# A change to a kernel

A Trainium2 kernel in raw Bass. Each change is traced through the code before it is run; then its result is given, and at the end why.

## The inputs

From the reference program:

~~~python
D_MODEL = 1024
BATCH = 1
SEQ = 256
DEPTH = 1
N_META = 16
CHUNK = 128
PAD_FRONT = CHUNK - N_META
D_MIX = D_MODEL
RET_HEADS = 4
RET_DK = D_MIX // 2 // RET_HEADS
RET_DV = D_MIX // 2 // RET_HEADS
MLSTM_HEADS = 4
MLSTM_DH = D_MIX // 2 // MLSTM_HEADS
CONV_K = 5
N_EXPERTS = 16
EC_CAPACITY = 2
D_FF = 128 * ((8 * D_MODEL // 3 + 127) // 128)
ROPE_BASE = 10000.0
EPS = 1e-6
NEG = -1e30
RET_QK = RET_HEADS * RET_DK
RET_V = RET_HEADS * RET_DV
ML_W = MLSTM_HEADS * MLSTM_DH
N_GATES = 4 * MLSTM_HEADS
PROJ_SIZES = (RET_QK, RET_QK, RET_V, RET_V, ML_W, ML_W, ML_W, ML_W, N_GATES)
PROJ_COLS = sum(PROJ_SIZES)
SPLIT_AT = tuple(int(s) for s in np.cumsum(PROJ_SIZES)[:-1])
DEPTH_2 = 2
N_EVEN = (DEPTH_2 + 1) // 2
N_ODD = DEPTH_2 // 2
NEG_INF = -1e30
Q_BLOCK = 128
FOX_WIDTH = D_MODEL // 2
FOX_HEAD_DIM = 64
FOX_HEADS = FOX_WIDTH // FOX_HEAD_DIM
SC_WIDTH = D_MODEL - FOX_WIDTH
SC_GROUPS = SC_WIDTH // 64
SC_K = 3
LRU_WIDTH = D_MODEL
LRU_BW = 256
RG_CONV_K = 4
def setup_inputs(seed=0):
    out = dict(first_inputs(seed))
    for name, value in second_inputs(seed + 1).items():
        if name != "x":
            out[name + "_2"] = value
    return out
def setup_inputs(seed=0):
    import zlib
    import numpy as np
    out = dict(_drawn_inputs(seed))
    spreads = {}
    factors = {'conv_b': 4.062,
     'g_mix_post_2': 2.719,
     'g_cross_pre_2': 3.533,
     'g_cross_post_2': 3.046,
     'g_ffn_pre_2': 2.792,
     'g_ffn_post_2': 4.259,
     'c_conv_b_2': 4.679,
     'c_b_a_2': 60.135,
     'c_b_i_2': 23.503}
    for name, (base, spread) in spreads.items():
        noise = np.random.default_rng([zlib.crc32(name.encode()), seed]).standard_normal(out[name].shape)
        drawn = base * np.exp(spread * noise) if base else spread * noise
        out[name] = jnp.asarray(drawn.astype(out[name].dtype))
    for name, factor in factors.items():
        out[name] = (out[name] * factor).astype(out[name].dtype)
    return out
~~~

## The kernel

This version passes the check below. Parts that the changes do not touch are left out, as marked.

~~~python
from contextlib import ExitStack
import numpy as np
import concourse.bass as bass
from concourse import mybir
P = 128
F32 = mybir.dt.float32
F32R = mybir.dt.float32r
U32 = mybir.dt.uint32
ALU = mybir.AluOpType
ACT = mybir.ActivationFunctionType
AX = mybir.AxisListType
D = 1024
KT = D // P
SEQ = 256
META = 16
T = META + SEQ
TT = (T + P - 1) // P
ROWS = [min(P, T - P * i) for i in range(TT)]
H = 4
# ... lines 20 to 27 left out
SLOTS = 11
SLOT = KT * 256
# ... lines 30 to 52 left out
def constants():
# ... lines 54 to 62 left out
    half = 64
# ... lines 64 to 67 left out
    rot = np.zeros((P, P), f)
# ... lines 69 to 91 left out
def build(nc, t, out, upto=99):
    with ExitStack() as ctx:
# ... lines 94 to 99 left out
        def S(name):
            if name not in sems:
                sems[name] = ctx.enter_context(nc.semaphore(name))
            return sems[name]
        bank = [ctx.enter_context(nc.psum_tensor(f"bank{i}", [P, 512], F32)) for i in range(8)]
        W = sb("weight_ring", SLOTS * SLOT)
# ... lines 106 to 108 left out
        SQ = sb("squares", KT * T)
# ... lines 110 to 118 left out
        def vec(name, i):
            tile, at, n = VEC_AT[name]
            return VC[:, tile * P + at + i:tile * P + at + i + 1]
# ... lines 122 to 128 left out
        def tiles(ap, n):
            return ap.rearrange("p (t n) -> p t n", t=n)
# ... lines 131 to 138 left out
        smax = small[:, 96:104]
# ... lines 140 to 146 left out
        uT = z(KT * T)
        QKP = z(8 * (T + 2 * PAD))
        NUM = QKP[:, 0:8 * T]
        QK = z(8 * T)
        mvT, moT, rqT, rkT, rvT, rgT = (z(H * T) for _ in range(6))
# ... lines 152 to 158 left out
        rot = z(P)
# ... lines 160 to 166 left out
        ret_rstd = QK[:, H * T:2 * H * T]
        HM = mvT
        RET = rvT
# ... lines 170 to 182 left out
        u2 = uT
# ... lines 184 to 188 left out
        ys = SQ[:, 0:512]
        Se = SQ[:, 512:512 + T]
# ... lines 191 to 200 left out
        fox_e = [cz(512), cz(512)]
        fox_nm = SQ[:, 0:512]
        fox_pt = [cz(512), cz(512)]
        fox_bar = SQ[:, 1280:1792]
        frow, frow2, frow3 = SQ[:, 512:768], SQ[:, 768:1024], SQ[:, 1024:1280]
# ... lines 206 to 220 left out
        A_CHUNKS = [("w_in", c) for c in (8, 9, 10, 11, 12, 13, 0, 1, 2, 3, 4, 5, 14, 15, 6, 7)]
        A_CHUNKS += [("w_out", c) for c in range(4)]
        NA = len(A_CHUNKS)
        C_CHUNKS = []
        for L in range(2):
            if L == 0:
                C_CHUNKS += [("ab", c) for c in range(12)]
# ... lines 228 to 235 left out
        A_USES = [len([k for k in range(NA) if k % SLOTS == s]) for s in range(SLOTS)]
        B_USES = [3 * EXP if s < ESLOTS else 0 for s in range(SLOTS)]
        def landed(s):
            return S(f"ring_landed{s}")
        class Projections:
            def __init__(self):
                self.entries = []
                self.taken = {"act": 0, "dve": 0}
                self.last = {}
            def add(self, bank_no, taker):
                before = self.last.get(bank_no)
                self.entries.append((bank_no, taker, before))
                self.taken[taker] += 1
                self.last[bank_no] = (taker, self.taken[taker])
# ... lines 250 to 256 stand in the diff
                if L == 0:
                    for k in range(12):
                        C["ab", k] = pj.add(k % 4, "act")
                    for k in range(4):
                        C["mix_out", 0, k] = pj.add(k % 4, "act")
                else:
                    for k in range(5):
                        C["c_in", k] = pj.add(k % 4, "act")
                    for k in range(8):
                        C["c_gates", k] = pj.add(k % 4, "act")
                    for k in range(5, 8):
                        C["c_in", k] = pj.add(k % 4, "act")
                    for k in range(4):
                        C["mix_out", 1, k] = pj.add(k % 4, "act")
                for k in range(4):
                    C["xq", L, k] = pj.add(k % 4, "act")
                for k in range(4):
                    C["xo", L, k] = pj.add(k % 4, "act")
                for k in range(FT // 2):
                    C["gate", L, k] = pj.add((2 * k) % 4, "dve")
                    C["up", L, k] = pj.add((2 * k + 1) % 4, "dve")
                for k in range(4):
                    C["down", L, k] = pj.add(k, "act")
        chunk_used = []
        for name, c in C_CHUNKS:
            L = int(name[-1]) if name[-1].isdigit() else None
            if name == "ab":
                entry = C["ab", c]
            elif name in ("ab_out", "c_out"):
                entry = C["mix_out", 0 if name == "ab_out" else 1, c]
            elif name == "c_in":
                entry = C["c_in", (c + 4) % 8]
            elif name in ("c_a", "c_i"):
                entry = C["c_gates", 3 if name == "c_a" else 7]
# ... lines 291 to 293 left out
            elif name[:-1] == "down":
                entry = C["down", L, 3]
            else:
                entry = C[name[:-1], L, c]
            chunk_used.append((S("proj_ready"), entry + 1))
        c_index = {key: k for k, key in enumerate(C_CHUNKS)}
# ... lines 300 to 303 left out
        def raw_slot(k):
            return W[:, (k % CSLOTS) * SLOT:(k % CSLOTS + 1) * SLOT]
        highs = rounded("weights_high_ring", "weight_ring", CSLOTS * SLOT, PSLOTS * SLOT)
        lows = rounded("weights_low_ring", "weight_ring", (CSLOTS + PSLOTS) * SLOT, PSLOTS * SLOT)
        x_high = rounded("input_high", "weight_ring", (CSLOTS + 2 * PSLOTS) * SLOT, SLOT)
        x_low = rounded("input_low", "squares", 0, SLOT)
        def part(ring, n):
            return ring[:, (n % PSLOTS) * SLOT:(n % PSLOTS + 1) * SLOT]
        def chunk_landed(eng, key):
            k = c_index[key]
# ... lines 314 to 316 left out
        def taken_after(who, k):
            return sum(1 for e in pj.entries[:k + 1] if e[1] == who)
        def pe_bank_free(pe, k):
            before = pj.entries[k][2]
            if before:
                pe.wait_ge(S(f"proj_taken_{before[0]}"), before[1])
        def proj_ready(eng, k):
            eng.wait_ge(S("proj_ready"), k + 1)
# ... lines 325 to 329 left out
        def _(sp):
# ... lines 331 to 348 left out
            for k, (name, c) in enumerate(A_CHUNKS):
                if k >= SLOTS:
                    sp.wait_ge(S("proj_ready"), 2 * (k - SLOTS + 1))
                src = w_in if name == "w_in" else w_out
                sp.dma_start(tiles(W[:, (k % SLOTS) * SLOT:(k % SLOTS + 1) * SLOT], KT),
                             src[:, :, 256 * c:256 * c + 256]).then_inc(landed(k % SLOTS), 16)
# ... lines 355 to 390 left out
            for s in range(ESLOTS):
                sp.wait_ge(S("proj_ready"), 2 * last_a_use(s))
                gate_load(0, s)
            sp.wait_ge(S("proj_ready"), 2 * NA)
# ... lines 395 to 446 left out
        def _(pool):
# ... lines 448 to 451 left out
            for name, dst in (("cos", cosT), ("sin", sinT), ("rot", rot)):
                pool.dma_start(dst, t[name]).then_inc(S("rotary_landed"), 16)
# ... lines 454 to 469 left out
            pool.wait_ge(S("proj_ready"), 2 * NA)
# ... lines 471 to 496 left out
        def _(pe):
            norms = [0]
            def norm_part(q, width):
                pe.wait_ge(S("norm_squares"), 4 * norms[0] + q + 1)
                sq = tiles(SQ[:, 0:KT * width], KT)
                for i in (2 * q, 2 * q + 1):
                    last = pe.matmul(bank[7][:, 0:width], ones[:], sq[:, i, :], start=(i == 0), stop=(i == KT - 1))
                if q == 3:
                    last.then_inc(S("norm_sum"), 1)
                    norms[0] += 1
            def norm_sum(width):
                for q in range(4):
                    norm_part(q, width)
            def column_tile(k, slot, off, moving, width, at=0, kt=KT, wait=True, done=True, fresh=None):
                if wait:
                    pe_bank_free(pe, k)
                w = tiles(W[:, slot * SLOT:(slot + 1) * SLOT], kt)
                for i in range(kt):
                    if fresh is not None:
                        pe.wait_ge(S("norm_out"), fresh + i + 1)
                    last = pe.matmul(bank[pj.entries[k][0]][:, at:at + width], w[:, i, off:off + P], moving[:, i, :],
                                     start=(i == 0), stop=(i == kt - 1))
                if done:
                    last.then_inc(S("proj_ready"), 1)
                return last
            def chunk_a(k):
                pe.wait_ge(landed(k % SLOTS), 16 * (k // SLOTS + 1))
# ... lines 524 to 538 left out
            norm_sum(T)
            u3 = tiles(uT, KT)
# ... lines 541 to 543 left out
            for g in range(2):
                for i in range(KT):
                    last = pe.matmul(bank[4 + g][0:8, 0:T], gw[:, i, 8 * g:8 * g + 8], u3[:, i, :],
# ... lines 547 to 551 left out
            def project_tile(n):
                k = n // 2
                if n % 2 == 0:
                    chunk_a(k)
                column_tile(A_FIRST[n], k % SLOTS, P * (n % 2), u3, T)
            def project_a(first, last_chunk):
                for n in range(2 * first, 2 * last_chunk):
                    project_tile(n)
            project_a(0, 6)
# ... lines 561 to 563 left out
                    for h in range(H):
                        last = pe.transpose(bank[dst_bank + j][0:ROWS[j], P * h:P * h + P],
                                            s3[:, h, P * j:P * j + ROWS[j]], ident[:])
                    last.then_inc(S("values_ready"), 1)
# ... lines 568 to 585 stand in the diff
            last.then_inc(S("acol_ready"), 1)
            qk = tiles(QK, 8)
            mv3 = tiles(mv, TT)
            def scores(q, k, gate, sem):
# ... lines 590 to 593 left out
            def stab(n):
                h, d = n // 2, n % 2
                r = 4 * d + h
                if n == 0:
                    pe.wait_ge(S("rotary_taken"), 2 * H)
# ... lines 599 to 601 left out
                pe.matmul(bank[7][:, 0:T], pick[0:8, P * r:P * r + P], sf[0:8, :], start=True, stop=True)\
                    .then_inc(S("stab_bcast"), 1)
            def span(d, j):
                return (P * j, T) if d == 0 else (0, min(T, P * (j + 1)))
            pe.wait_ge(S("acol_taken"), 1)
            pe.wait_ge(S("tables_landed"), 7 * 16)
            stab(0)
            scores(qk[:, 0, :], qk[:, H, :], (S("qk_ready"), 8), "m_scores")
            for n in range(8):
                h, d = n // 2, n % 2
                r = 4 * d + h
                if n + 1 < 8:
                    stab(n + 1)
                project_tile(24 + n)
                pt = tiles(SQ[:, (n % 2) * 816:(n % 2 + 1) * 816], TT)
# ... lines 617 to 644 left out
            def head_variance(sq, first_bank, n):
                sq3 = tiles(sq, H)
                pe.wait_ge(S("hn_squares"), n + 1)
                for h in range(H):
                    last = pe.matmul(bank[first_bank + h][:, 0:T], ones[:], sq3[:, h, :], start=True, stop=True)
                last.then_inc(S("hn_var"), 1)
            rq3, rk3, rv3 = tiles(rqT, H), tiles(rkT, H), tiles(rv, TT)
            pe.wait_ge(S("rot_out"), 8)
            pe.wait_ge(S("args_ready"), 8)
            for h in range(H):
                scores(rq3[:, h, :], rk3[:, h, :], (S("m_probs"), 8) if h == 0 else (S("r_probs"), h), "r_scores")
                if h == 0:
                    pe.wait_ge(S("hm_ready"), 1)
                    pe.wait_ge(S("proj_taken_act"), 32)
                    head_mean(HM, 0)
                if h == 2:
                    head_variance(hm_squares, 0, 0)
                pt = tiles(SQ[:, (h % 2) * 816:(h % 2 + 1) * 816], TT)
                pe.wait_ge(S("r_probs"), h + 1)
                if h:
                    pe.wait_ge(S("ret_taken"), h)
                for j in range(TT):
                    last = pe.matmul(bank[7][:, 0:T], rv3[0:ROWS[j], j, P * h:P * h + P], pt[0:ROWS[j], j, :],
                                     start=(j == 0), stop=(j == TT - 1))
# ... lines 669 to 683 stand in the diff
            u23 = tiles(u2, KT)
            for j in range(TT):
                for i in range(KT):
                    last = pe.matmul(bank[4][0:ROWS[j], 16 * j:16 * j + 16], u23[:, i, P * j:P * j + ROWS[j]], rw[:, i, :],
# ... lines 688 to 690 left out
            for n in range(2 * TT):
                j, half = n // 2, n % 2
                b = [0, 1, 2, 3, 5, 6][n]
                for i in range(4):
                    last = pe.transpose(bank[b][0:ROWS[j], P * i:P * i + P], u23[:, 4 * half + i, P * j:P * j + ROWS[j]], ident[:])
# ... lines 696 to 711 left out
            norm_sum(256)
# ... lines 713 to 726 left out
            def hidden(e, first_bank, sem, use):
                for s in range(ESLOTS):
# ... lines 729 to 731 left out
                    w = W[:, s * DFF:(s + 1) * DFF].rearrange("p (f j) -> p f j", j=FT)
                    for c, (lo, hi) in enumerate(HCHUNKS):
                        for half in range(2):
                            last = pe.matmul(bank[first_bank + c][MPAD * half:MPAD * half + MPAD, 0:(hi - lo) * HF],
                                             xs3[:, s, :], w[:, lo:hi, HF * half:HF * half + HF],
# ... lines 737 to 753 left out
            with pe.Fori(0, EXP) as e:
# ... lines 755 to 776 left out
                for j in range(FT):
# ... lines 778 to 783 left out
                    for half in range(2):
                        last = pe.matmul(bank[6][MPAD * half:MPAD * half + MPAD, :], hidT[:, at:at + MPAD],
                                         W[:, j * D + 512 * half:j * D + 512 * half + 512],
# ... lines 787 to 793 left out
            pe.wait_ge(S("scatter_taken"), 8 * (EXP + 1))
            norm_sum(256)
            hn3 = tiles(hN, KT)
            outs = [8 * 5]
            def norm_done():
                outs[0] += 8
                pe.wait_ge(S("norm_out"), outs[0])
            def pair(key, entry, moving, fresh=False):
                s = chunk_landed(pe, key)
                pe_bank_free(pe, entry)
                for half in range(2):
                    last = column_tile(entry, s, P * half, moving, 256, at=256 * half, wait=False, done=False,
                                       fresh=outs[0] - 8 if fresh and half == 0 else None)
                last.then_inc(S("proj_ready"), 1)
            def pre_normed():
                norm_sum(256)
                outs[0] += 8
            def post_normed(pairs):
                for k, one in enumerate(pairs):
                    one()
                    if k:
                        norm_part(k - 1, 256)
                norm_part(3, 256)
                outs[0] += 8
            def transpose_probs(n, e2, src, pairs):
# ... lines 819 to 821 left out
                for qi in range(2):
                    for m in range(2):
                        last = pe.transpose(bank[7][:, 256 * m + P * qi:256 * m + P * qi + P],
                                            src[:, 256 * qi + P * m:256 * qi + P * m + P], ident[:])
                last.then_inc(S("pt_ready"), 1)
            def split_landed(key):
                k = c_index[key]
# ... lines 829 to 840 left out
            def pair3(key, entry):
                high, low = (tiles(w, KT) for w in split_landed(key))
                xh, xl = tiles(x_high, KT), tiles(x_low, KT)
                pe_bank_free(pe, entry)
                for half in range(2):
                    c = slice(P * half, P * half + P)
                    last = three_passes(bank[pj.entries[entry][0]][:, 256 * half:256 * half + 256],
                                        [((high[:, i, c], low[:, i, c]), (xh[:, i, :], xl[:, i, :])) for i in range(KT)],
                                        True, True)
                last.then_inc(S("proj_ready"), 1)
            att = [0]
            for L in range(2):
                pre_normed()
                if L == 0:
# ... lines 855 to 857 left out
                    for i in range(KT):
                        last = pe.matmul(bank[6][0:8, 0:256], fw[:, i, :], hn3[:, i, :], start=(i == 0), stop=(i == KT - 1))
                    last.then_inc(S("fox_logits"), 1)
                    for k in range(4):
                        pair(("ab", k), C["ab", k], hn3)
                    for k in (4, 5):
                        s = chunk_landed(pe, ("ab", k))
                        pe_bank_free(pe, C["ab", k])
                        w = tiles(W[:, s * SLOT:(s + 1) * SLOT], KT)
                        for m in range(2):
                            for i in range(KT):
                                last = pe.matmul(bank[k % 4][:, 256 * m:256 * m + 256], hn3[:, i, P * m:P * m + P], w[:, i, :],
                                                 start=(i == 0), stop=(i == KT - 1))
                        last.then_inc(S("proj_ready"), 1)
                    q3, k3, v3 = tiles(fq, 4), tiles(fk, 4), fv
                    def fox_scores(n):
# ... lines 874 to 876 left out
                        for qi in range(2):
                            pe.matmul(bank[5][:, 256 * qi:256 * qi + 256], q3[r:r + 64, n // 2, P * qi:P * qi + P],
# ... lines 879 to 881 left out
                    pe.wait_ge(S("proj_taken_act"), taken_after("act", C["ab", 5]))
                    pe.wait_ge(S("fox_row_ready"), 1)
                    pe.wait_ge(S("fox_tables"), 32)
                    fox_scores(0)
                    for n in range(8):
                        if n < 7:
                            fox_scores(n + 1)
                        if n < 6:
                            pair(("ab", 6 + n), C["ab", 6 + n], hn3)
                        transpose_probs(n, None, fox_e[n % 2], None)
                        pe.wait_ge(S("pt_taken"), n + 1)
                        if n and n % 2 == 0:
                            pe.wait_ge(S("att_out_taken"), n // 2)
                        r = 64 * (n % 2)
                        for m in range(2):
                            at = 512 * (n // 4) + 256 * m + 64 * (n % 4)
                            last = pe.matmul(bank[4][r:r + 64, 0:256], v3[:, at:at + 64], fox_pt[n % 2][:, 256 * m:256 * m + 256],
# ... lines 899 to 902 left out
                else:
                    for k in range(5):
                        pair(("c_in", (k + 4) % 8), C["c_in", k], hn3, k == 0)
                    lu3 = tiles(lu, KT)
                    pe.wait_ge(S("lru_conv"), KT)
                    for k in range(8):
# ... lines 909 to 911 left out
                        w = tiles(W[:, s * SLOT:(s + 1) * SLOT], KT)
                        b = k % 4
                        pe_bank_free(pe, C["c_gates", k])
                        for half in range(2):
                            for i in range(2):
                                last = pe.matmul(bank[k % 4][:, 256 * half:256 * half + 256], w[:, 2 * b + i, P * half:P * half + P],
                                                 lu3[:, 2 * b + i, :], start=(i == 0), stop=(i == 1))
                        last.then_inc(S("proj_ready"), 1)
                    for k in range(5, 8):
                        pair(("c_in", (k + 4) % 8), C["c_in", k], hn3)
                    pe.wait_ge(S("mixed"), 3)
                y3 = tiles(yT, KT)
                post_normed([lambda k=k: pair(("ab_out" if L == 0 else "c_out", k), C["mix_out", L, k], y3)
                             for k in range(4)])
                pre_normed()
                for k in range(4):
                    pair((f"xq{L}", k), C["xq", L, k], hn3, k == 0)
                xq3 = tiles(xq, KT)
# ... lines 930 to 939 stand in the diff
                n0 = 8 + 4 * L
                cross_scores(n0)
                for n in range(n0, n0 + 4):
                    h = n % 4
                    if n < n0 + 3:
# ... lines 945 to 947 left out
                    if n == n0:
# ... lines 949 to 959 left out
                post_normed([lambda k=k: pair((f"xo{L}", k), C["xo", L, k], xo3) for k in range(4)])
                pre_normed()
                pair((f"gate{L}", 0), C["gate", L, 0], hn3, True)
# ... lines 963 to 968 left out
                for b in range(4):
                    pe_bank_free(pe, C["down", L, b])
                for c in range(FT // 2):
                    high, low = (tiles(w, 2) for w in split_landed((f"down{L}", c)))
                    pe.wait_ge(S("hidden_split"), L * (FT // 2) + c + 1)
                    for i in range(KT):
# ... lines 975 to 978 left out
                        if c == FT // 2 - 1 and i % 2 == 1:
                            last.then_inc(S("proj_ready"), 1)
                    if c < FT // 2 - 1:
                        last.then_inc(S("ffn_down_used"), 1)
                norm_sum(256)
# ... lines 984 to 986 left out
            for n in range(4):
                j, half = n // 2, n % 2
                for i in range(4):
                    last = pe.transpose(bank[n][:, P * i:P * i + P], x3[:, 4 * half + i, P * j:P * j + P], ident[:])
                last.then_inc(S("out_ready"), 1)
        @block.scalar
        def _(act):
            steps = [0]
            def after(ins):
                steps[0] += 1
                ins.then_inc(S("act_step"), 1)
                act.wait_ge(S("act_step"), steps[0])
# ... lines 999 to 1001 left out
            def squares_pair(q, src, width):
                act.activation(tiles(SQ[:, 0:KT * width], KT)[:, 2 * q:2 * q + 2, :], src, ACT.Square)\
# ... lines 1004 to 1009 left out
            def rstd(width):
                n = norms[0]
                norms[0] += 1
                act.wait_ge(S("norm_sum"), n + 1)
# ... lines 1014 to 1024 left out
            ht3, u3 = tiles(hT[:], KT), tiles(uT, KT)
# ... lines 1026 to 1055 left out
            def take(k, dst, func=ACT.Copy, scale=1.0, src=None):
                proj_ready(act, k)
                b = bank[pj.entries[k][0]]
                act.activation(dst, b[:, 0:T] if src is None else src(b), func, scale=scale)\
                   .then_inc(S("proj_taken_act"), 1)
            def values(dst, first, count):
                d3 = tiles(dst, TT)
                for j in range(TT):
                    act.wait_ge(S("values_ready"), count + j + 1)
                    act.activation(d3[0:ROWS[j], j, :], bank[4 + j][0:ROWS[j], :], ACT.Copy).then_inc(S("values_taken"), 1)
# ... lines 1066 to 1106 left out
            act.wait_ge(S("proj_taken_act"), 32)
            act.activation(QK[:, 0:H * T], rgT, ACT.Tanh, scale=0.5).then_inc(S("rg_tanh"), 1)
# ... lines 1109 to 1112 left out
            def hn_rstd(dst, first_bank, n):
# ... lines 1114 to 1118 left out
                act.activation(dst, dst, ACT.Exp, scale=-0.5).then_inc(S("hn_rstd"), 1)
            ret3 = tiles(RET, H)
            for h in range(H):
                if h == 1:
                    hn_squares(HM, hm_squares, 0)
                if h == 3:
                    hn_rstd(hm_rstd, 0, 0)
                act.wait_ge(S("ret_ready"), h + 1)
                act.activation(ret3[:, h, :], bank[7][:, 0:T], ACT.Copy).then_inc(S("ret_taken"), 1)
            hn_squares(RET, SQ[:, 0:H * T], 1)
            hn_rstd(ret_rstd, 4, 1)
# ... lines 1130 to 1135 left out
            for j in range(TT):
                last = act.activation(a3[0:ROWS[j], j, :], bank[4][0:ROWS[j], 16 * j:16 * j + 16], ACT.Exp,
                                      bias=smax[0:ROWS[j], j:j + 1], accum_out=ssum[0:ROWS[j], j:j + 1])
                last.then_inc(S("router_exps"), 1)
            ut3 = tiles(utok, TT)
            for n in range(2 * TT):
                j, half = n // 2, n % 2
                act.wait_ge(S("utok_ready"), n + 1)
                act.activation(ut3[0:ROWS[j], j, 512 * half:512 * half + 512], bank[[0, 1, 2, 3, 5, 6][n]][0:ROWS[j], :], ACT.Copy)\
# ... lines 1145 to 1152 left out
            act.wait_ge(S("norm_sum"), 3)
# ... lines 1154 to 1176 left out
            x3, hn3, y3 = tiles(xT, KT), tiles(hN, KT), tiles(yT, KT)
# ... lines 1178 to 1186 left out
            def post_norm(entries):
                for n, k in enumerate(entries):
                    proj_ready(act, k)
                    b = bank[pj.entries[k][0]]
                    squares_pair(n, tiles(b[:], 2), 256)
                    act.activation(hN[:, 512 * n:512 * n + 512], b[:], ACT.Copy).then_inc(S("proj_taken_act"), 1)
                rstd(256)
                outs[0] += 8
# ... lines 1195 to 1201 stand in the diff
                    last.then_inc(S("att_exps"), 1)
            def take_probs(n, dst):
                act.wait_ge(S("pt_ready"), n + 1)
                act.activation(dst, bank[7][:], ACT.Copy).then_inc(S("pt_taken"), 1)
            for L in range(2):
                pre_norm()
                if L == 0:
                    act.wait_ge(S("magnitudes"), 4)
                    after(act.activation(frow2[0:8], frow2[0:8], ACT.Exp, scale=-1.0))
                    act.activation(frow2[0:8], frow2[0:8], ACT.Ln, bias=1.0).then_inc(S("log_terms"), 1)
                    for k in range(6):
                        dst = (fq, fk, fv)[k // 2]
                        take(C["ab", k], dst[:, 512 * (k % 2):512 * (k % 2) + 512], src=lambda b: b[:])
                    att_softmax(0, fox_e[0], 1.0, False)
                    for n in range(8):
                        if n < 6:
                            dst = (fb, fc, fu)[n // 2]
                            take(C["ab", 6 + n], dst[:, 512 * (n % 2):512 * (n % 2) + 512], src=lambda b: b[:])
                        if n < 7:
                            att_softmax(n + 1, fox_e[(n + 1) % 2], 1.0, False)
                        take_probs(n, fox_pt[n % 2])
                        if n % 2 == 1:
                            act.wait_ge(S("att_out"), n + 1)
                            ins = act.activation(y3[:, n // 2, :], bank[4][:, 0:256], ACT.Copy)
                            ins.then_inc(S("att_out_taken"), 1)
                    act.wait_ge(S("att_out_taken"), 4)
                else:
# ... lines 1229 to 1232 left out
                    def gelu_in(k):
                        entry = C["c_in", 4 + k]
                        proj_ready(act, entry)
                        b = bank[pj.entries[entry][0]]
                        act.activation(SQ[:, 512 * k:512 * k + 512], b[:], ACT.Square).then_inc(S("gelu_square"), 1)
                        act.activation(lgate[:, 512 * k:512 * k + 512], b[:], ACT.Copy).then_inc(S("proj_taken_act"), 1)
                    def gelu_tanh(k):
                        act.wait_ge(S("gelu_cubic"), k + 1)
                        v = SQ[:, 512 * k:512 * k + 512]
# ... lines 1242 to 1246 left out
                    for k in range(8):
                        dst, hb = (ta, half_a) if k < 4 else (ti, half_i)
                        b = k % 4
                        proj_ready(act, C["c_gates", k])
                        src = bank[pj.entries[C["c_gates", k]][0]]
                        act.activation(dst[:, 512 * b:512 * b + 256], src[:, 0:256], ACT.Tanh, bias=hb[:, 2 * b:2 * b + 1], scale=0.5)
                        act.activation(dst[:, 512 * b + 256:512 * b + 512], src[:, 256:512], ACT.Tanh,
                                       bias=hb[:, 2 * b + 1:2 * b + 2], scale=0.5).then_inc(S("proj_taken_act"), 1)
                        if k < 4:
                            act.wait_ge(S("proj_taken_act"), taken_after("act", C["c_gates", k]))
# ... lines 1257 to 1275 left out
                n0 = 8 + 4 * L
                att_softmax(n0, att_e[0], 1.0 / 16, True)
                for n in range(n0, n0 + 4):
                    if n < n0 + 3:
                        att_softmax(n + 1, att_e[(n + 1) % 2], 1.0 / 16, True)
                    take_probs(n, att_pt[n % 2])
# ... lines 1282 to 1285 left out
                for k in range(FT // 2):
                    n = L * (FT // 2) + k
                    proj_ready(act, C["gate", L, k])
                    if k >= 2:
                        act.wait_ge(S("hidden_split"), n - 1)
                    act.activation(fth[k % 2], bank[pj.entries[C["gate", L, k]][0]][:], ACT.Tanh, scale=0.5)\
# ... lines 1292 to 1294 left out
            for n in range(4):
                j, half = n // 2, n % 2
                act.wait_ge(S("out_ready"), n + 1)
                act.activation(tiles(yT, 2)[:, j, 512 * half:512 * half + 512], bank[n][:], ACT.Copy).then_inc(S("out_rows"), 1)
        @block.vector
        def _(dve):
            steps = [0]
            def after(ins):
                steps[0] += 1
                ins.then_inc(S("dve_step"), 1)
                dve.wait_ge(S("dve_step"), steps[0])
            norms = [0]
            def norm_apply(src3, gain, layer_at, dst3, width):
                n = norms[0]
                for i in range(KT):
                    last = dve.scalar_tensor_tensor(out=dst3[:, i, :], in0=src3[:, i, :], scalar=vec(gain, layer_at + i),
# ... lines 1311 to 1318 left out
            ht3, u3 = tiles(hT[:], KT), tiles(uT, KT)
# ... lines 1320 to 1368 left out
            for i in range(8):
                dve.wait_ge(S("proj_taken_act"), i + 1)
# ... lines 1371 to 1384 left out
            def unit_args(n):
                h, d = n // 2, n % 2
                r = 4 * d + h
                pt = tiles(SQ[:, (n % 2) * 816:(n % 2 + 1) * 816], TT)
# ... lines 1389 to 1402 left out
            def unit_probs(n):
                h, d = n // 2, n % 2
                pt = tiles(SQ[:, (n % 2) * 816:(n % 2 + 1) * 816], TT)
# ... lines 1406 to 1413 left out
            dve.wait_ge(S("rotary_landed"), 48)
            dve.wait_ge(S("qk_ready"), 8)
            for n in range(8):
                src = tiles(rqT if n < H else rkT, H)[:, n % H, :]
                tmp = SQ[:, (n % 2) * T:(n % 2 + 1) * T]
                dve.wait_ge(S("rotary_ready"), n + 1)
                dve.tensor_tensor(tmp, bank[7][:, 0:T], sinT, ALU.mult).then_inc(S("rotary_taken"), 1)
                after(dve.tensor_tensor(src, src, cosT, ALU.mult))
                dve.wait_ge(S("rotary_taken"), n + 1)
# ... lines 1423 to 1448 left out
            dve.wait_ge(S("proj_taken_act"), 28)
# ... lines 1450 to 1459 left out
            def head_apply(src, rstd, n, gain, out_tile):
                s3, rs = tiles(src, H), tiles(rstd, H)
                dve.wait_ge(S("hn_rstd"), n + 1)
                for h in range(H):
                    last = dve.scalar_tensor_tensor(out=u3[:, out_tile + h, :], in0=s3[:, h, :], scalar=vec(gain, h), in1=rs[:, h, :],
                                                    op0=ALU.mult, op1=ALU.mult)
                return last
            for h in range(H):
# ... lines 1468 to 1470 left out
                pt = tiles(SQ[:, (h % 2) * 816:(h % 2 + 1) * 816], TT)
# ... lines 1472 to 1474 left out
                if h == 0:
                    head_centre(HM, 0, 0)
            head_apply(HM, hm_rstd, 0, "mlstm_gn_g", H).then_inc(S("y_ready"), 1)
            dve.wait_ge(S("rg_tanh"), 1)
            after(dve.scalar_tensor_tensor(out=rgT, in0=QK[:, 0:H * T], scalar=1.0, in1=rgT, op0=ALU.add, op1=ALU.mult))
            head_centre(RET, 4, 1)
            after(head_apply(RET, ret_rstd, 1, "ret_gn_g", 0))
            dve.scalar_tensor_tensor(out=uT[:, 0:H * T], in0=uT[:, 0:H * T], scalar=0.5, in1=rgT, op0=ALU.mult,
                                     op1=ALU.mult).then_inc(S("y_ready"), 1)
            for i in range(KT):
                k = A_OUT[i]
                proj_ready(dve, k)
                dve.tensor_tensor(ht3[:, i, :], ht3[:, i, :], bank[pj.entries[k][0]][:, 0:T], ALU.add)\
                   .then_inc(S("proj_taken_dve"), 1)
            if upto < 2:
# ... lines 1490 to 1494 left out
            dve.tensor_reduce(smax[:, 0:2], b3[:, 0:2, :], AX.X, ALU.max, negate=True).then_inc(S("router_max"), 1)
            dve.tensor_reduce(smax[0:ROWS[2], 2:3], b3[0:ROWS[2], 2:3, :], AX.X, ALU.max, negate=True).then_inc(S("router_max"), 1)
# ... lines 1497 to 1539 left out
            dve.wait_ge(S("norm_sum"), 3)
# ... lines 1541 to 1565 left out
            x3, hn3, y3 = tiles(xT, KT), tiles(hN, KT), tiles(yT, KT)
            wait_rstd()
            norm_apply(ht3[:, :, META:T], "final_norm_g", 0, x3, 256)
            def pre_norm(gain, L):
                wait_rstd()
                norm_apply(x3, gain, 8 * L, hn3, 256)
            scaled = [0]
            def post_norm(gain, L):
                wait_rstd()
                for i in range(KT + 1):
                    if i < KT:
                        scaled[0] += 1
                        dve.scalar_tensor_tensor(out=hn3[:, i, :], in0=hn3[:, i, :], scalar=vec(gain, 8 * L + i),
                                                 in1=RSTD[:, 0:256], op0=ALU.mult, op1=ALU.mult).then_inc(S("post_scaled"), 1)
                    if i:
                        dve.wait_ge(S("post_scaled"), scaled[0] - (i < KT))
                        dve.tensor_tensor(x3[:, i - 1, :], x3[:, i - 1, :], hn3[:, i - 1, :], ALU.add).then_inc(S("norm_out"), 1)
            def att_normalise(n, buf):
                s = slice(2 * (n % 2), 2 * (n % 2) + 2)
                dve.wait_ge(S("att_exps"), 2 * n + 2)
# ... lines 1586 to 1591 left out
            def split_weights_to(end):
                while splits[0] < len(split_chunks) and split_chunks[splits[0]] < end:
# ... lines 1594 to 1600 left out
                    cols = slice(256 * POOL_TILES, SLOT)
# ... lines 1602 to 1604 left out
            for L in range(2):
                pre_norm("g_mix_pre_2", L)
                if L == 0:
# ... lines 1608 to 1618 left out
                    def fox_args(n):
# ... lines 1620 to 1624 left out
                        ins = dve.scalar_tensor_tensor(out=fox_e[n % 2], in0=bank[5][:], scalar=0.125, in1=fox_nm, op0=ALU.mult, op1=ALU.add)
                        ins.then_inc(S("att_scores_taken"), 1)
                        dve.wait_ge(S("att_scores_taken"), n + 1)
                        dve.tensor_reduce(smax[:, 2 * (n % 2):2 * (n % 2) + 2], tiles(fox_e[n % 2], 2), AX.X, ALU.max, negate=True)\
                           .then_inc(S("att_max"), 1)
                    fox_args(0)
                    for n in range(8):
                        if n < 7:
                            fox_args(n + 1)
                        att_normalise(n, fox_e[n % 2])
                        if n == 7:
                            cu3, fu3, fb3 = tiles(cu, 4), tiles(fu, 4), tiles(fb, 4)
                            dve.memset(cu3[:, :, 0:2], 0.0)
                            dve.wait_ge(S("proj_taken_act"), taken_after("act", C["ab", 11]))
                            after(dve.tensor_tensor(cu3[:, :, 2:258], tiles(fc, 4), fu3, ALU.mult))
                            for i in range(4):
                                ins = dve.tensor_scalar(fu3[:, i, :], cu3[:, i, 0:256], vec("ab_conv_w_2", i), None, ALU.mult)
                            after(ins)
                            for tap in (1, 2):
                                for i in range(4):
                                    ins = dve.scalar_tensor_tensor(out=fu3[:, i, :], in0=cu3[:, i, tap:tap + 256],
                                                                   scalar=vec("ab_conv_w_2", 4 * tap + i), in1=fu3[:, i, :],
# ... lines 1647 to 1651 left out
                else:
                    lup3, lu3, lg3 = tiles(lup, KT), tiles(lu, KT), tiles(lgate, KT)
                    ta3, ti3, lr3, sq3 = tiles(ta, KT), tiles(ti, KT), tiles(lr, KT), tiles(SQ[:, 0:2048], KT)
                    dve.memset(lup3[:, :, 0:3], 0.0).then_inc(S("lru_pads"), 1)
                    for k in range(4):
                        dve.wait_ge(S("proj_taken_act"), taken_after("act", C["c_in", k]))
                        for i in (2 * k, 2 * k + 1):
                            after(dve.tensor_scalar(lu3[:, i, :], lup3[:, i, 0:256], vec("c_conv_w_2", i), vec("c_conv_b_2", i),
                                                    ALU.mult, ALU.add))
                            for tap in (1, 2, 3):
                                ins = dve.scalar_tensor_tensor(out=lu3[:, i, :], in0=lup3[:, i, tap:tap + 256],
                                                               scalar=vec("c_conv_w_2", 8 * tap + i), in1=lu3[:, i, :],
# ... lines 1664 to 1667 left out
                    def gelu_cubic(k):
                        v, x = SQ[:, 512 * k:512 * k + 512], lgate[:, 512 * k:512 * k + 512]
                        dve.wait_ge(S("gelu_square"), k + 1)
                        after(dve.tensor_scalar(v, v, 0.044715, 1.0, ALU.mult, ALU.add))
                        dve.wait_ge(S("proj_taken_act"), taken_after("act", C["c_in", 4 + k]))
                        dve.tensor_tensor(v, v, x, ALU.mult).then_inc(S("gelu_cubic"), 1)
                    def gelu_out(k):
                        c = slice(512 * k, 512 * k + 512)
                        dve.wait_ge(S("gelu_tanh"), k + 1)
                        after(dve.scalar_tensor_tensor(out=SQ[:, c], in0=SQ[:, c], scalar=1.0, in1=lgate[:, c], op0=ALU.add, op1=ALU.mult))
                        return dve.scalar_tensor_tensor(out=yT[:, c], in0=SQ[:, c], scalar=0.5, in1=lu[:, c], op0=ALU.mult, op1=ALU.mult)
# ... lines 1679 to 1681 left out
                    dve.wait_ge(S("proj_taken_act"), taken_after("act", C["c_gates", 7]))
# ... lines 1683 to 1696 left out
                post_norm("g_mix_post_2", L)
                pre_norm("g_cross_pre_2", L)
                n0 = 8 + 4 * L
                def cross_max(n):
# ... lines 1701 to 1711 stand in the diff
                post_norm("g_cross_post_2", L)
                pre_norm("g_ffn_pre_2", L)
                dve.wait_ge(S("norm_out"), 40 + 8 * 6 * L + 8 * 6 - 8)
                after(dve.tensor_copy(x_high, hN))
                dve.tensor_tensor(x_low, hN, x_high, ALU.subtract).then_inc(S("input_split"), 1)
                split_weights_to(ffn_at + 4)
                for k in range(FT // 2):
# ... lines 1719 to 1721 left out
                    dve.scalar_tensor_tensor(out=fth[k % 2], in0=fth[k % 2], scalar=1.0, in1=bank[pj.entries[kg][0]][:],
                                             op0=ALU.add, op1=ALU.mult).then_inc(S("proj_taken_dve"), 1)
                    dve.wait_ge(S("proj_taken_dve"), taken_after("dve", kg))
                    proj_ready(dve, ku)
                    hid_k = fth[k % 2]
                    dve.scalar_tensor_tensor(out=hid_k, in0=hid_k, scalar=0.5, in1=bank[pj.entries[ku][0]][:],
# ... lines 1728 to 1735 left out
_INS = ["x", "meta_tokens", "mix_norm_g", "w_in", "b_gates", "conv_w", "conv_b", "ret_decay_logit", "ret_gn_g",
# ... lines 1737 to 1754 left out
~~~

## The check

Each version is built for the chip and then run in the instruction-level simulator with its race detector on. The run must end, and the outputs must be finite and agree with the reference within bounds. A version can fail by a data race, a semaphore race, a deadlock, NaN or inf, wrong values, a read of memory that it has not written, or a refusal by the build. The simulator fills memory that was never written with NaN and refuses most reads of bytes that still belong to an earlier tile.

## Change 1, to the kernel above

~~~diff
--- before.py
+++ after.py
@@ -250,7 +250,7 @@
                 return len(self.entries) - 1
         pj = Projections()
         A_FIRST = [pj.add(k % 2, "act") for k in range(32)]
-        A_OUT = [pj.add(k % 2, "dve") for k in range(8)]
+        A_OUT = [pj.add(k % 4, "dve") for k in range(8)]
         if True:
             C = {}
             for L in range(2):
@@ -568,18 +568,18 @@
             pe.wait_ge(S("proj_taken_act"), 12)
             pe.wait_ge(S("gates_taken"), 2)
             values_to_tokens(mvT, 4)
-            project_a(6, 12)
+            project_a(6, 8)
+            pe.wait_ge(S("rotary_landed"), 48)
+            for n in range(2 * H):
+                project_tile(16 + n)
+                pe.wait_ge(S("proj_taken_act"), 13 + n)
+                if n:
+                    pe.wait_ge(S("rotary_taken"), n)
+                src = tiles(rqT if n < H else rkT, H)[:, n % H, :]
+                pe.matmul(bank[7][:, 0:T], rot, src, start=True, stop=True).then_inc(S("rotary_ready"), 1)
             pe.wait_ge(S("values_taken"), TT)
             pe.wait_ge(S("proj_taken_act"), 24)
             values_to_tokens(rvT, 4)
-            pe.wait_ge(S("rotary_landed"), 48)
-            for n in range(2 * H):
-                if n == 0:
-                    pe.wait_ge(S("values_taken"), 2 * TT)
-                else:
-                    pe.wait_ge(S("rotary_taken"), n)
-                src = tiles(rqT if n < H else rkT, H)[:, n % H, :]
-                pe.matmul(bank[7][:, 0:T], rot, src, start=True, stop=True).then_inc(S("rotary_ready"), 1)
             pe.wait_ge(S("gate_rows_ready"), 1)
             for j in range(TT):
                 last = pe.transpose(bank[3][0:ROWS[j], 8 * j:8 * j + 8], Bb[0:8, P * j:P * j + ROWS[j]], ident[0:8, 0:8])
@@ -669,15 +669,32 @@
                 last.then_inc(S("ret_ready"), 1)
             pe.wait_ge(S("ret_taken"), H)
             head_mean(RET, 4)
+            def out_part(n, first, end):
+                k = 16 + n // 2
+                if n % 2 == 0 and first == H:
+                    chunk_a(k)
+                if first == H:
+                    pe_bank_free(pe, A_OUT[n])
+                w = tiles(W[:, (k % SLOTS) * SLOT:(k % SLOTS + 1) * SLOT], KT)
+                for i in range(first, end):
+                    last = pe.matmul(bank[pj.entries[A_OUT[n]][0]][:, 0:T], w[:, i, P * (n % 2):P * (n % 2) + P], u3[:, i, :],
+                                     start=(i == H), stop=(i == H - 1))
+                if first == 0:
+                    last.then_inc(S("proj_ready"), 1)
+            pe.wait_ge(S("y_ready"), 1)
+            for n in range(4):
+                out_part(n, H, KT)
             head_variance(SQ[:, 0:H * T], 4, 1)
             pe.wait_ge(S("y_ready"), 2)
-            for k in range(16, NA):
-                chunk_a(k)
-                for half in range(2):
-                    column_tile(A_OUT[2 * (k - 16) + half], k % SLOTS, P * half, u3, T)
+            for n in range(KT):
+                if n >= 4:
+                    out_part(n, H, KT)
+                out_part(n, 0, H)
+                if n >= 3 and n % 2 == 1:
+                    norm_part((n - 3) // 2, T)
+            norm_part(3, T)
             if upto < 2:
                 return
-            norm_sum(T)
             pe.wait_ge(S("norm_out"), 16)
             pe.wait_ge(S("router_w_landed"), 16)
             rw = tiles(RW[:], KT)
@@ -930,10 +947,10 @@
                 kk = kT2[:, 2048 * L:2048 * L + 2048]
                 def cross_scores(n):
                     h = n % 4
-                    pe.wait_ge(S("att_exps"), 2 * n)
+                    pe.wait_ge(S("att_exps"), 2 * n - 2)
                     for qi in range(2):
                         for i in range(2):
-                            last = pe.matmul(bank[5][:, 256 * qi:256 * qi + 256], xq3[:, 2 * h + i, P * qi:P * qi + P],
+                            last = pe.matmul(bank[4 + n % 2][:, 256 * qi:256 * qi + 256], xq3[:, 2 * h + i, P * qi:P * qi + P],
                                              kk[:, 256 * (2 * h + i):256 * (2 * h + i) + 256], start=(i == 0), stop=(i == 1))
                     last.then_inc(S("att_scores"), 1)
                 pe.wait_ge(S("proj_taken_act"), taken_after("act", C["xq", L, 3]))
@@ -1195,7 +1212,7 @@
             def att_softmax(n, buf, scale, from_bank):
                 act.wait_ge(S("att_max"), n + 1)
                 for qi in range(2):
-                    src = (bank[5] if from_bank else buf)[:, 256 * qi:256 * qi + 256]
+                    src = (bank[4 + n % 2] if from_bank else buf)[:, 256 * qi:256 * qi + 256]
                     last = act.activation(buf[:, 256 * qi:256 * qi + 256], src, ACT.Exp,
                                           bias=smax[:, 2 * (n % 2) + qi:2 * (n % 2) + qi + 1], scale=scale,
                                           accum_out=ssum[:, 2 * (n % 2) + qi:2 * (n % 2) + qi + 1])
@@ -1701,11 +1718,13 @@
                     dve.wait_ge(S("att_scores"), n + 1)
                     s = slice(2 * (n % 2), 2 * (n % 2) + 2)
                     if n > n0:
-                        dve.wait_ge(S("att_exps"), 2 * n)
-                    after(dve.tensor_reduce(smax[:, s], tiles(bank[5][:], 2), AX.X, ALU.max, negate=True))
+                        dve.wait_ge(S("att_exps"), 2 * n - 2)
+                    after(dve.tensor_reduce(smax[:, s], tiles(bank[4 + n % 2][:], 2), AX.X, ALU.max, negate=True))
                     dve.tensor_scalar(smax[:, s], smax[:, s], 1.0 / 16, None, ALU.mult).then_inc(S("att_max"), 1)
+                cross_max(n0)
                 for n in range(n0, n0 + 4):
-                    cross_max(n)
+                    if n < n0 + 3:
+                        cross_max(n + 1)
                     att_normalise(n, att_e[n % 2])
                 ffn_at = c_index[f"gate{L}", 0]
                 split_weights_to(ffn_at + 2)
~~~

### Trace

1. The hunks in order.
- Hunk 1: `A_OUT` banks go from `k % 2` to `k % 4`; this alters the `before` entries for banks 0 to 3.
- Hunk 2: `project_a(6, 12)` becomes `project_a(6, 8)`; tiles 16 to 23 are interleaved with the rotary matmuls into `bank[7]`. The wait `values_taken >= 2 * TT` is removed and `proj_taken_act >= 13 + n` is added. `values_to_tokens(rvT, 4)` now follows the rotary loop.
- Hunk 3: the output projection is split into K tiles 4..7 and 0..3. The first parts of n = 0..3 run after `y_ready >= 1`. `norm_sum(T)` is spread as `norm_part` calls.
- Hunk 4: cross scores go to `bank[4 + n % 2]`, with the wait `att_exps >= 2n - 2`.
- Hunk 5: ScalarE reads `bank[4 + n % 2]`.
- Hunk 6: VectorE reads `bank[4 + n % 2]`, and `cross_max` runs one trip ahead.

2. Which tile holds what. `A_CHUNKS` lists w_in chunks 8,9,10,11,12,13,0,1,2,3,4,5,14,15,6,7, two tiles each. With 512 columns per part, tiles 0-7 are the mLSTM q and k, 8-11 mv, 12-15 rq, 16-19 rk, 20-23 rv. Rotary trip n reads rq head n (tile 12 + n) for n < 4 and rk head n - 4 (tile 16 + n - 4 = 12 + n) after that. `proj_taken_act >= 13 + n` means tile 12 + n is taken: 13 at n = 0, 17 at n = 4, 20 at n = 7. Tile 16 + n is issued before that wait, so the tile needed is always issued. The source reads are ordered.

3. Can the rotary loop block? Trip 1 waits `rotary_taken >= 1`. VectorE raises it only after `dve.wait_ge(S("qk_ready"), 8)`. The convolution work before it waits `proj_taken_act >= i + 1` for i < 8, which needs only tiles 0-7. Whether `qk_ready` or the gate-row work needs an act step placed after `take` of tile 23 is decided in act lines 1066 to 1106 and dve lines 1320 to 1413, which are left out. On the printed lines no cycle forms.

4. The removed wait `values_taken >= 2 * TT`. `values` reads `bank[4 + j]`, j = 0..2, so banks 4, 5, 6; the rotary writes bank 7 only. What else did the wait cover? The next printed writer of those banks is `scores(..., "m_scores")`, whose body (590 to 593) is left out. It comes after `pe.wait_ge(S("acol_taken"), 1)`, and the acol transposes are issued after the rv transposes. If ScalarE raises `acol_taken` after its `values` copies, the order holds; the incrementing line is left out. The earlier use of bank 7, the first norm sum, is consumed before `u3` exists, which tile 12 needs. The rotary `tmp` in `SQ[0:544]` is now written earlier; other `SQ` users in that window are not printed.

5. Bank reuse in hunk 1. `A_OUT[0]` and `A_OUT[1]` wait `proj_taken_act` 31 and 32. `A_OUT[2]` and `A_OUT[3]` have `before = None`, so `pe_bank_free` waits on nothing. Who last read banks 2 and 3? `head_variance(hm_squares, 0, 0)` writes banks 0..3 and `hn_rstd(hm_rstd, 0, 0)` reads them on ScalarE, ending in `hn_rstd` +1. VectorE's `head_apply(HM, ...)` waits `hn_rstd >= 1` and then raises `y_ready` to 1. The new `pe.wait_ge(S("y_ready"), 1)` therefore frees all four banks. For n = 4..7, `before` is ("dve", 1..4), raised by the add of tile n - 4, which follows `proj_ready` of `out_part(n - 4, 0, H)`, already issued. Later `C["ab", 0..3]` wait dve 5..8, all reached.

6. Accumulation flags. `out_part(n, H, KT)` runs i = 4..7 with `start=(i == H)`; `out_part(n, 0, H)` runs i = 0..3 with stop at i = 3. Each open group has its own bank, 0 to 3. Between the two parts `head_variance(SQ..., 4, 1)` writes banks 4..7 and `norm_part` bank 7. The Trainium skill (PSUM — Partial Sum Buffer) states that a first matmul clears bits only in its own bank, so the partial sums survive. Each tile gets all 8 K tiles and one `proj_ready` increment, in order n = 0..7.

7. Operands of the early part. It reads `u3[:, 4:8]`, written by `head_apply(HM, ..., H)` with `y_ready` on the last of its four instructions. VectorE then writes only `u3[:, 0:4]`, disjoint bytes. Weights: k = 16, 17 for n = 0..3, slots 5 and 6, `landed >= 32`; their loads wait `proj_ready >= 12` and 14. k = 18, 19 are awaited at n = 4, 6. Odd n follows its even partner's wait. Slot reuse waits on `proj_ready`, raised only by the second part.

8. Can the early part deadlock? PE waits `y_ready >= 1` after `head_mean(RET, 4)`. VectorE raises it before `head_centre(RET, 4, 1)` and needs only `hn_rstd >= 1`, issued by ScalarE at h = 3 before `ret_taken` reaches 4. The wait is met.

9. The spread norm. `norm_part(0)` follows n = 3, (1) n = 5, (2) n = 7, then (3). Part q waits `norm_squares >= 4 + q + 1` and reads `sq` tiles 2q, 2q + 1, which need `ht3` tiles already projected: 0,1 at n = 3; 4,5 at n = 7. If ScalarE's squares (1130 to 1135, left out) wait per pair or for all 8 adds matters: a wait for all 8 would block at n = 3. The `squares_pair` and `4 * norms[0] + q + 1` form counts per pair. Bank 7's last reader is `hn_rstd(ret_rstd, 4, 1)`, covered by `y_ready >= 2`. No other matmul enters bank 7 inside the group.

10. Cross scores. L = 0: n = 8 bank 4, 9 bank 5, 10 bank 4, 11 bank 5. `att_exps >= 2n - 2` means both exps of trip n - 2 are done, the last reader of the same bank; they follow `att_max >= n - 1`, so VectorE's reduce is done too. At n = 10 the wait is 18. VectorE's `smax[:, s]` rewrite waits the same count. At n = n0 the earlier trips lie behind the norms. VectorE reads bank n + 1 while ScalarE reads bank n: different banks. Order check: `cross_max(n + 1)` needs scores n + 1, which need exps 2n, independent of `att_normalise(n)`.

11. Does bank 4 have another user in the cross loop? The FoX output uses bank 4, but it ends before. The bank of the cross-attention output matmul (945 to 959, act 1282 to 1285) is left out. Also `att_e[(n + 1) % 2]` reuse: `att_softmax(n + 1)` follows `take_probs(n - 1)` and its wait on `pt_ready`, so the transposes have finished.

12. Weighing. No printed line gives a fault. Open points rest on unseen lines: the cross output bank, the squares' waits, `acol_taken`. The riskiest new access is the early write into banks 2 and 3 without a bank-free wait, closed by `pe.wait_ge(S("y_ready"), 1)`. The forecast is a pass, with a data race as the next most likely outcome.

Verdict before the run: it passes the check (chance of passing: 66 in 100).

### Result

The version failed with a data race.

~~~text
PsumBankConflict: PSUM bank conflict (core 0): PE WRITE(bank4) and the earlier Activation READ(bank4) both use PSUM bank 4, partitions 0-31, and nothing orders them: the earlier instruction is Activation instruction #78 and engine PE is only synchronized with Activation instructions through #77.
Prior Instruction I-6819 : ACT Activation wait:S[values_ready]>=4 out=[dt.float32@arena_set+14624:[[24960, 128], [1, 512]]] in=[dt.float32@bank4_set:[[512, 128], [1, 512]], 0, 1, 0] func=ActivationFunctionType.Copy  update:S[values_taken]++1
Current Instruction I-1215 :  PE Matmult wait:S[qk_ready]>=8 out=[dt.float32@bank4_set:[[512, 128], [1, 272]]] in=[dt.float32@arena_set+4384:[[24960, 128], [1, 272]], dt.float32@arena_set+5472:[[24960, 128], [1, 128]]] start_tensor_calc=True stop_tensor_calc=True tile_size=(128, 128) tile_position=(0, 0) 
~~~

## Trying a fix

The message pairs a PE write of bank4 that waits `qk_ready` >= 8, so it belongs to `scores(..., "m_scores")`, with an ACT read of bank4 that waits `values_ready` >= 4. With TT = 3, the fourth values count is the first copy of the rv transposes. After `values_to_tokens(rvT, 4)`, PE waits for no `values_taken` above TT. Change 1 deleted `values_taken >= 2 * TT` with the old rotary loop. Step 4 left this open and hoped that `acol_taken` covered it; the run shows that it does not. The repair waits for all three rv copies, count 6, before the first scores matmul. Beside `acol_taken` that wait also precedes any later PE read of `rv`, and the interleaved rotary loop stays free. The other bank waits printed in the change show no such gap.

~~~diff
--- before.py
+++ after.py
@@ -605,4 +605,5 @@
                 return (P * j, T) if d == 0 else (0, min(T, P * (j + 1)))
             pe.wait_ge(S("acol_taken"), 1)
+            pe.wait_ge(S("values_taken"), 2 * TT)
             pe.wait_ge(S("tables_landed"), 7 * 16)
             stab(0)
~~~

Count 6 is reached only when the copies from banks 4, 5 and 6 have completed, so the scores matmuls are ordered after them. PE has already issued the rv transposes, so ScalarE can likely reach its copies without anything placed behind the new wait; the old code waited even earlier. What remains are faults the first one hid: the squares' waits in the spread norm and the cross output bank, both on unprinted lines. A pass is more likely than not. Chance of passing: 82 in 100.

The patched version passed the check.

The pass bears out the missing wait and shows that neither the squares' waits nor the cross output bank fails the check; the patched version was not run on a chip. The patch is a cure: it orders all three rv copies before `scores` and keeps every hunk. It also puts `stab(0)`, whose printed matmul writes bank 7, behind the wait. By the printed lines the wait could stand directly before the `scores` call instead.

## Why change 1 failed

The rule comes from the message and from the Trainium skill (PSUM — Partial Sum Buffer): two engines on one bank and quadrant need a semaphore between them. Before the change, the full-count wait at rotary trip 0 stood between `values_to_tokens(rvT, 4)` and `scores`. A chip is exposed too (not run): that page states that an overlap raises a collision error with wrong reads, and an early matmul would overwrite rv values not yet copied.

The trace in hindsight. Step 4 reached the place: it named banks 4, 5, 6 and `scores` as the next writer. It then left the question on a condition: "If ScalarE raises `acol_taken` after its `values` copies, the order holds". Step 12 listed `acol_taken` among its open points, yet forecast a pass.

The printed code pointed the other way. The removed wait guarded a matmul into `bank[7]`, which `values` never reads, so its purpose likely lay with a later writer of banks 4 to 6. After the change, no printed PE line waits for `values_taken` above 3, while `values` raises it to 6. A deleted guard with no printed replacement should have outranked the bank 2 and 3 writes that step 12 called riskiest.

Step 6 has a slip that does not bear on the failure: no `norm_part` runs between the two parts of a tile. The first one follows `out_part(3, 0, H)`, when the groups of n = 0..3 are closed, and for n = 4..7 the two parts stand side by side. Only `head_variance(SQ[:, 0:H * T], 4, 1)` lies between the parts of n = 0..3.

To carry over. When a reordering drops a wait that did not match the bank of the instruction beside it, find the next access by another engine to each of the banks whose readers raise that semaphore, and require that it be ordered after the last of those reads of its own bank, by a wait for that read's count or by anything else that implies it. Where only an unseen increment could cover it, rank it as the likely race.
